# A change to a kernel

A Trainium2 kernel in raw Bass. Each change is traced through the code before it is run; then its result is given, and at the end why.

## The inputs

From the reference program:

~~~python
D_MODEL = 1024
BATCH = 1
SEQ = 256
DEPTH = 1
N_HEADS_ATTN = 8
HEAD_DIM = 64
ROPE_DIM = HEAD_DIM // 4
ROPE_THETA = 500000.0
N_HEADS_IDX = 8
IDX_DIM = 64
TOPK_MAX = 256
Q_BLOCK = 128
N_POOL_GROUPS = 4
POOL_GROUP_DIM = 64
POOL_WINDOWS = (2, 4, 8, 16)
N_MEM = 256
N_HEADS_MEM = 4
N_BRANCHES = 3
N_EXPERTS = 32
TOP_K = 4
D_EXPERT = D_MODEL
SWIGLU_ALPHA = 1.702
SWIGLU_LIMIT = 7.0
MOE_BLOCK = 128
EPS = 1e-6
ATTN_W = N_HEADS_ATTN * HEAD_DIM
POOL_W = N_POOL_GROUPS * POOL_GROUP_DIM
MEM_W = N_HEADS_MEM * HEAD_DIM
IDXQ_W = N_HEADS_IDX * IDX_DIM
IN_SPLITS = (ATTN_W, ATTN_W, ATTN_W, IDXQ_W, IDX_DIM, N_HEADS_IDX, POOL_W, MEM_W)
IN_W = sum(IN_SPLITS)
kernel_name = "hybrid_dsa_pool_memory_moe_block"
_drawn_inputs = setup_inputs
def setup_inputs(seed: int = 0) -> dict:
    key = jax.random.key(seed)
    ks = jax.random.split(key, 24)
    f32 = jnp.float32
    L = DEPTH
    def nrm(k, shape, fan_in):
        return jax.random.normal(k, shape, f32) * (fan_in ** -0.5)
    def gain(k, shape):
        return 1.0 + 0.05 * jax.random.normal(k, shape, f32)
    def bias(k, shape, s=0.02):
        return s * jax.random.normal(k, shape, f32)
    return {
        "x": jax.random.normal(ks[0], (BATCH, SEQ, D_MODEL), f32),
        "mem": jax.random.normal(ks[1], (BATCH, N_MEM, D_MODEL), f32),
        "norm_mix_g": gain(ks[2], (L, D_MODEL)),
        "w_in": nrm(ks[3], (L, D_MODEL, IN_W), D_MODEL),
        "w_gate": nrm(ks[4], (L, D_MODEL, N_BRANCHES * D_MODEL), D_MODEL),
        "b_gate": bias(ks[5], (L, N_BRANCHES * D_MODEL)),
        "w_proj_attn": nrm(ks[6], (L, ATTN_W, D_MODEL), ATTN_W),
        "w_proj_pool": nrm(ks[7], (L, POOL_W, D_MODEL), POOL_W),
        "w_proj_mem": nrm(ks[8], (L, MEM_W, D_MODEL), MEM_W),
        "pool_w_group": nrm(ks[9], (L, N_POOL_GROUPS, POOL_GROUP_DIM, POOL_GROUP_DIM), POOL_GROUP_DIM),
        "pool_scale": gain(ks[10], (L, POOL_W)),
        "mem_norm_g": gain(ks[11], (L, D_MODEL)),
        "w_mem_kv": nrm(ks[12], (L, D_MODEL, 2 * MEM_W), D_MODEL),
        "w_out": nrm(ks[13], (L, D_MODEL, D_MODEL), D_MODEL),
        "norm_ffn_g": gain(ks[14], (L, D_MODEL)),
        "w_router": nrm(ks[15], (L, D_MODEL, N_EXPERTS), D_MODEL),
        "b_router": bias(ks[16], (L, N_EXPERTS), 0.01),
        "w_up": nrm(ks[17], (L, N_EXPERTS, D_MODEL, 2 * D_EXPERT), D_MODEL),
        "b_up": bias(ks[18], (L, N_EXPERTS, 2 * D_EXPERT)),
        "w_down": nrm(ks[19], (L, N_EXPERTS, D_EXPERT, D_MODEL), D_EXPERT),
        "b_down": bias(ks[20], (L, N_EXPERTS, D_MODEL)),
        "norm_final_g": gain(ks[21], (D_MODEL,)),
    }
def setup_inputs(seed=0):
    import zlib
    import numpy as np
    out = dict(_drawn_inputs(seed))
    spreads = {}
    factors = {'b_gate': 3.714, 'mem_norm_g': 3.436, 'b_up': 5.587, 'b_down': 6.378}
    for name, (base, spread) in spreads.items():
        noise = np.random.default_rng([zlib.crc32(name.encode()), seed]).standard_normal(out[name].shape)
        drawn = base * np.exp(spread * noise) if base else spread * noise
        out[name] = __import__('jax').numpy.asarray(drawn.astype(out[name].dtype))
    for name, factor in factors.items():
        out[name] = (out[name] * factor).astype(out[name].dtype)
    return out
~~~

## The kernel

This version passes the check below. Parts that the changes do not touch are left out, as marked.

~~~python
from contextlib import ExitStack
import concourse.bass as bass
from concourse import mybir
F32 = mybir.dt.float32
BF16 = mybir.dt.bfloat16
F32R = mybir.dt.float32r
I32 = mybir.dt.int32
ALU = mybir.AluOpType
ACT = mybir.ActivationFunctionType
AX = mybir.AxisListType
P = 128
S = 256
B = S // P
D = 1024
KC = D // P
M = 256
HEADS = 8
IHEADS = 8
MHEADS = 4
MPAIRS = MHEADS // 2
PAIRS = (MHEADS + HEADS) // 2
HD = 64
ROPE = 16
HALF = ROPE // 2
TOPK = S // 4
G = 4
NE = 32
TOP = 4
FE = 1024
EPS = 1e-6
ALPHA = 1.702
LIMIT = 7.0
SLOTS = 64
MAX_ROUNDS = S // SLOTS
BIG = 3.0e38
TAKEN = -3.4e38
UNSEL = -1.0e30
C_Q, C_K, C_V, C_IQ, C_IK, C_IW, C_U, C_QM = 0, 512, 1024, 1536, 2048, 2112, 2120, 2376
IN_W = 2632
A_W = C_QM - C_IK
GB = 2 * KC + 2
G2 = GB + 3 * KC
N_CONST = 9
RING_SLOTS = 4
RS = 4096
FRONT = ["A", "IQ", "Q", "K", "V", "QM", "KV", "G0", "G1", "G2", "G3", "G4", "G5", "PA", "PPM", "O0", "O1"]
UP_W = 2 * FE
UP_CHUNKS = D // P
DOWN_W = 2 * D
DOWN_SLOTS = FE // P // 2
DOWN0 = UP_CHUNKS * UP_W
RING_W = DOWN0 + DOWN_SLOTS * DOWN_W
PIECE_W = 2 * UP_W
UP_PIECES = UP_CHUNKS // 2
DOWN_PIECES = DOWN_SLOTS // 2
PIECES = UP_PIECES + DOWN_PIECES
WSLOTS = 12
GROUP = 8
LOOP = 2
LOOPS = NE // LOOP
assert UP_W == DOWN_W and NE % GROUP == 0 and LOOP * PIECES == WSLOTS
UNITS = [(name, "rows", j) for name in ("A", "IQ", "Q", "K", "V") for j in range(KC // 2)]
UNITS += [("QM", "cols", c) for c in range(2)]
UNITS += [(f"G{g}", "cols", c) for g in range(6) for c in range(4)]
UNITS += [("P", "cols", f) for f in range(D // P)]
UNITS += [(f"O{hf}", "rows", j) for hf in range(2) for j in range(KC // 2)]
P_UNIT = UNITS.index(("P", "cols", 0))
O_UNIT = UNITS.index(("O0", "rows", 0))
assert FRONT.index("PPM") == FRONT.index("PA") + 1 and FRONT.index("PA") % RING_SLOTS < RING_SLOTS - 1
XE_BANK, PUT_BANK, ACT_BANK, DOWN_BANK, XET_BANK = 2, 5, 0, 5, 1
SUM_BANKS = (3, 4, 6, 7)
UNIT_SLOTS = 3
OUT_PLACES = (3, 1, 4)
assert (O_UNIT + 1) % UNIT_SLOTS == 1
UNIT_W = 1024
def psum_jobs():
    jobs = [("gains", "dve")]
    jobs += [(("xT", j), "dve") for j in range(4)]
    jobs += [(("A", b), "dve") for b in range(B)]
# ... lines 80 to 90 left out
    for m in range(PAIRS):
        jobs += [(("gate", 4 * m + i), "act") for i in range(2)]
        jobs += [(("pT", 2 * m + i), "act") for i in range(2)]
        if m + 1 < PAIRS:
            jobs += [(("sc", 2 * m + 2 + i), "act" if m + 1 < MPAIRS else "dve") for i in range(2)]
            jobs += [(("gate", 4 * m + 2 + i), "act") for i in range(2)] + [(("o", m), "dve")]
        else:
# ... lines 98 to 107 left out
JOBS = psum_jobs()
FILLED = {name: n + 1 for n, (name, _) in enumerate(JOBS)}
BANK = {name: n % 8 for n, (name, _) in enumerate(JOBS)}
OWNER = dict(JOBS)
EMPTIED = {}
# ... lines 113 to 118 left out
LAST_USE = {"KV": FILLED["vm"]}
LAST_SPLIT = {name: n + 1 for n, (name, _, _) in enumerate(UNITS)}
# ... lines 121 to 134 left out
def unit_place(u):
    return u % UNIT_SLOTS if u < O_UNIT else OUT_PLACES[(u - O_UNIT) % UNIT_SLOTS]
def hybrid_layer_kernel(nc, x, mem, w_in, w_gate, w_proj_attn, w_proj_pool, w_proj_mem, gains, pool_w_group,
# ... lines 138 to 140 left out
    with ctx:
        def sb(name, shape, dt=F32):
            return ctx.enter_context(nc.sbuf_tensor(name, shape, dt))
        def sem(name):
            return ctx.enter_context(nc.semaphore(name))
# ... lines 146 to 148 left out
        def unit_at(n, hi_at, lo_at):
            return [nc.alloc_sbuf_tensor_at(f"unit_{part}{n}", [P, UNIT_W], F32R, offset=o)
                    for part, o in (("hi", hi_at), ("lo", lo_at))]
# ... lines 152 to 160 left out
        def at(name, shape, offset, dt=F32):
            return nc.alloc_sbuf_tensor_at(name, shape, dt, offset=offset)
# ... lines 163 to 188 left out
        hot = at("hot", [P, SLOTS], memT_at + 4 * PIECE_W + 4 * B * SLOTS, BF16)
# ... lines 190 to 203 left out
        ident = sb("ident", [P, P])
        iota = sb("iota", [P, P])
        before = sb("before", [P, P], BF16)
# ... lines 207 to 225 left out
        def view(area, start, *dims):
            n = 1
            for d in dims:
                n *= d
            flat = area[:].rearrange("p a b -> p (a b)") if len(area.shape) == 3 else area[:]
            flat = flat[:, start:start + n]
            if len(dims) == 2:
                return flat.rearrange("p (a b) -> p a b", a=dims[0])
            if len(dims) == 3:
                return flat.rearrange("p (a b c) -> p a b c", a=dims[0], b=dims[1])
            return flat
# ... lines 237 to 268 left out
        b_part = misc[:, :].bitcast(BF16)
        wr_s = rope_t[:, :, :, :].rearrange("p a h r -> p (a h r)").rearrange("p (k e) -> p k e", e=NE)
        parts_T = view(gate_area, 2048, B, P)
        glu = view(gate_area, 2048, FE // 2)
        lin = view(gate_area, 2560, FE // 2)
        act_s = lin
        xeT = view(gate_area, 3072, KC // 2, P)
        actT = view(gate_area, 3584, KC // 2, P)
# ... lines 277 to 285 left out
        psum = ctx.enter_context(nc.psum_tensor("psum", [P, 8, 512], F32))
# ... lines 287 to 311 left out
        lin_ready = sem("lin_ready")
# ... lines 313 to 334 left out
        slots_ready = sem("slots_ready")
        put_ready = sem("put_ready")
        gathered = sem("gathered")
        xe_copied = sem("xe_copied")
        xe_turned = sem("xe_turned")
        xe_ready = sem("xe_ready")
        put_turned = sem("put_turned")
        putT_ready = sem("putT_ready")
        glu_done = sem("glu_done")
        up_done = sem("up_done")
        piece_used = sem("piece_used")
        glu_ready = sem("glu_ready")
        sig_ready = sem("sig_ready")
        act_ready = sem("act_ready")
        act_turned = sem("act_turned")
        actT_ready = sem("actT_ready")
        y_ready = sem("y_ready")
        put_done = sem("put_done")
        stored = sem("stored")
        block = ctx.enter_context(nc.Block())
        def ring_block(n, cols):
            s = (n % RING_SLOTS) * RS
            return ring[:, s:s + KC * cols].rearrange("p (k n) -> p k n", n=cols)
        def rows(w):
            return w.rearrange("(k p) n -> p k n", p=P)
        def unit_views(u):
            name, kind, j = UNITS[u]
            cols = {"A": A_W, "QM": 256, "P": D}.get(name, 512)
            w = ring_block(FRONT.index("PA" if name == "P" else name), cols)
            src = w[:, 2 * j:2 * j + 2, :] if kind == "rows" else w[:, :, j * P:(j + 1) * P]
            k, n = src.shape[1], src.shape[2]
            hi, lo = (buf[:, 0:k * n] for buf in unit_buf[unit_place(u)])
            return src, hi.rearrange("p (k n) -> p k n", n=n), lo.rearrange("p (k n) -> p k n", n=n)
        def block_arrived(eng, name):
            n = FRONT.index(name)
            eng.wait_ge(got_block[n % RING_SLOTS], 16 * (n // RING_SLOTS + 1))
            return n
        def both_arrived(eng):
            block_arrived(eng, "PA")
            n = FRONT.index("PPM")
            eng.wait_ge(got_block[n % RING_SLOTS], 16 * (n // RING_SLOTS + 2))
        def bank(name):
            return psum[:, BANK[name], :]
        def rounds_of(eng):
            return nc.values_load(rounds_i[0:1, 0:1], engines=[eng.engine], min_val=1, max_val=MAX_ROUNDS)
        @block.sync
        def _(sp):
# ... lines 382 to 392 left out
            def turn_bias():
                sp.wait_ge(bias_split, 1)
                for i in range(3):
                    for q in range(4):
                        rows_of, row = slice(NE * q, NE * (q + 1)), slice(NE * i, NE * (i + 1))
                        sp.dma_start(b_part[row, 512 * q:512 * q + 512], b_split[i][rows_of, 0:512])\
                          .then_inc(got_parts, 16)
                        sp.dma_start(b_part[row, UP_W + 256 * q:UP_W + 256 * q + 256], b_split[i][rows_of, 512:768])\
                          .then_inc(got_parts, 16)
# ... lines 402 to 427 left out
            def load(e, n, slot):
                if n < UP_PIECES:
                    src_w = w_up[bass.ds(e, 1), n, :, :].rearrange("a p n -> (a p) n")
                else:
                    src_w = w_down[bass.ds(e, 1), n - UP_PIECES, :, :].rearrange("a p n -> (a p) n")
                sp.dma_start(wslot[slot], src_w).then_inc(got_piece[slot], 16)
            last = {n % RING_SLOTS: name for n, name in enumerate(FRONT)}
            def load_over(name):
                for q in range(RING_SLOTS):
                    if last[q] == name:
                        load(0, q, q)
# ... lines 439 to 461 left out
            def load_loop(n, g):
                for m in range(WSLOTS):
                    sp.wait_ge(piece_used, n * WSLOTS + (m - WSLOTS + 1))
                    load(g * LOOP + m // PIECES, m % PIECES, m)
            with sp.Fori(1, LOOPS) as g:
# ... lines 467 to 469 left out
            with sp.If(rounds > 1):
                with sp.Fori(1, rounds) as r:
                    with sp.Fori(0, LOOPS) as g:
                        load_loop(r * LOOPS + g, g)
            sp.wait_ge(glu_done, NE * rounds)
            sp.dma_start(gf_bc, norm_final_g.to_broadcast([P, D])).then_inc(got_late, 16)
            for n in range(2 * B):
# ... lines 477 to 481 left out
        def _(pool):
            nc.gpsimd.memset(ones, 1.0).then_inc(ones_set, 1)
            for u in range(len(UNITS)):
                src, hi, lo = unit_views(u)
                pool.wait_ge(hi_ready, u + 1)
                nc.gpsimd.tensor_tensor(lo, src, hi.bitcast(F32), ALU.subtract).then_inc(lo_ready, 1)
        @block.scalar
        def _(act):
            own = [0]
            def link(ins):
                own[0] += 1
                ins.then_inc(act_own, 1)
                act.wait_ge(act_own, own[0])
            act.dma_start(ident[:], ident_c).then_inc(got_ident, 16)
            act.dma_start(graw[0:gains.shape[0], :], gains).then_inc(got_gains, 16)
            def squares_of(src, at, b, unused=None):
                return nc.scalar.activation(view(gate_area, 2048 + 1024 * b, D) if unused is None else unused, src[:, b, :],
                                            ACT.Square, accum_out=st[:, at + b:at + b + 1])
            def root(at):
                nc.scalar.activation(st[:, at + 4:at + 6], st[:, at:at + 2], ACT.Sqrt, bias=eps_s[:, 0:1],
                                     scale=1.0 / D).then_inc(squares, 1)
            def split(u):
# ... lines 504 to 513 left out
                src, hi, _ = unit_views(u)
                nc.scalar.activation(hi, src, ACT.Copy).then_inc(hi_ready, 1)
            act.wait_ge(got_eps, 1)
            nc.scalar.activation(warm[:], eps_s[:], ACT.Sqrt)
# ... lines 518 to 522 left out
            def empty(name):
                act.wait_ge(bank_filled, FILLED[name])
                return bank(name)
# ... lines 526 to 543 left out
            def copy(name, dst, part=None):
                t = empty(name)
                src_ap = t if part is None else part(t)
                nc.scalar.activation(dst, src_ap, ACT.Copy).then_inc(act_emptied, 1)
            def pair(t):
                return t.rearrange("p (c s) -> p c s", c=2)
# ... lines 550 to 592 left out
            def gate(m):
                t = empty(("gate", m))
                nc.scalar.activation(gates[:, m, :], t[:, 0:S], ACT.Tanh, bias=gate_b[:, m:m + 1], scale=0.5)\
                  .then_inc(act_emptied, 1)
                u = 22 + m + UNIT_SLOTS
                if u < len(UNITS):
                    split(u)
# ... lines 600 to 617 left out
            def copy_pT(n):
                t = empty(("pT", n))
                if n >= 2:
                    act.wait_ge(bank_filled, FILLED["o", n // 2 - 1])
                if n < MHEADS:
                    nc.scalar.activation(pT_s[:, n % 2, :], t, ACT.Copy).then_inc(act_emptied, 1)
                else:
                    nc.scalar.activation(pT_s[:, n % 2, 0:S + P], t[:, 0:S + P], ACT.Copy).then_inc(act_emptied, 1)
            act.wait_ge(dve_emptied, EMPTIED["mix"])
            exps(0)
# ... lines 628 to 649 left out
            def copy_x2T(b, hf):
                t = empty(("x2T", b, hf))
                nc.scalar.activation(x2T[:, 4 * hf:4 * hf + 4, b * P:(b + 1) * P],
                                     t.rearrange("p (k s) -> p k s", k=4), ACT.Copy).then_inc(act_emptied, 1)
            copy_x2T(0, 0)
            copy_x2T(1, 0)
# ... lines 656 to 663 left out
            for b in range(B):
                nc.scalar.activation(parts_T[:, b, :], empty(("part", b))[:, 0:P], ACT.Copy).then_inc(act_emptied, 1)
            act.wait_ge(sums_ready, 1)
            root(16)
# ... lines 668 to 670 left out
            ins.then_inc(route_exp, 1)
            def copy_gathered(i):
                act.wait_ge(gathered, i + 1)
                nc.scalar.activation(xe_s, psum[:, XE_BANK, :], ACT.Copy).then_inc(xe_copied, 1)
            copy_gathered(0)
            act.wait_ge(route_done, 1)
            rounds = rounds_of(act)
            with act.Fori(0, rounds) as r:
                with act.Fori(0, NE // GROUP) as g:
                    for u in range(GROUP):
                        e = g * GROUP + u
                        i = r * NE + e
                        act.wait_ge(glu_ready, i + 1)
                        nc.scalar.activation(psum[:, ACT_BANK, :], glu, ACT.Sigmoid, scale=ALPHA).then_inc(sig_ready, 1)
                        copy_gathered(i + 1)
                        act.wait_ge(put_turned, i + 1)
                        nc.scalar.activation(putT[:], psum[:, PUT_BANK, 0:B * P].rearrange("p (b c) -> p b c", b=B),
                                             ACT.Copy).then_inc(putT_ready, 1)
                        act.wait_ge(act_turned, i + 1)
                        nc.scalar.activation(actT, psum[:, ACT_BANK, :].rearrange("p (q c) -> p q c", c=P), ACT.Copy)\
                          .then_inc(actT_ready, 1)
            nc.scalar.activation(warm[:], eps_s[:], ACT.Sqrt)
            for b in range(B):
                act.wait_ge(put_done, 2 * (b + 1))
                both = psum[:, SUM_BANKS[2 * b]:SUM_BANKS[2 * b] + 2, :].rearrange("p a n -> p (a n)")
                nc.scalar.activation(view(gate_area, 0, D), both, ACT.Square,
                                     accum_out=st[:, 24 + b:25 + b]).then_inc(last_squares, 1)
                act.wait_ge(last_squares, b + 1)
                nc.scalar.activation(st[:, 28 + b:29 + b], st[:, 24 + b:25 + b], ACT.Sqrt, bias=eps_s[:, 0:1],
                                     scale=1.0 / D).then_inc(squares, 1)
        @block.vector
        def _(dve):
            own = [0]
            def link(ins):
                own[0] += 1
                ins.then_inc(dve_own, 1)
                dve.wait_ge(dve_own, own[0])
            nc.vector.memset(eps_s[:], EPS).then_inc(got_eps, 1)
            def inverse_rms(at, count):
                dve.wait_ge(squares, count)
                nc.vector.reciprocal(st[:, at + 6:at + 8], st[:, at + 4:at + 6]).then_inc(inverse, 1)
                dve.wait_ge(inverse, count)
            def scale_rows(dst, src, at, count):
                inverse_rms(at, count)
                for b in range(B):
                    nc.vector.tensor_scalar(dst[:, b, :], src[:, b, :], st[:, at + 6 + b:at + 7 + b], None, ALU.mult)\
                      .then_inc(scaled, 1)
            def empty(name):
                dve.wait_ge(bank_filled, FILLED[name])
                return bank(name)
# ... lines 721 to 744 left out
            def rotate(t, b, heads):
                v = t[:, b, :].rearrange("p (h d) -> p h d", h=heads)
                cc = rope[:, b:b + 1, 0:ROPE].to_broadcast([P, heads, ROPE])
                s1 = rope[:, b:b + 1, ROPE:ROPE + HALF].to_broadcast([P, heads, HALF])
                s2 = rope[:, b:b + 1, ROPE + HALF:2 * ROPE].to_broadcast([P, heads, HALF])
                c, s = rope_t[:, 0, 0:heads, :], rope_t[:, 1, 0:heads, :]
                nc.vector.tensor_tensor(c, v[:, :, 0:ROPE], cc, ALU.mult)
                nc.vector.tensor_tensor(s[:, :, 0:HALF], v[:, :, HALF:ROPE], s1, ALU.mult)
                link(nc.vector.tensor_tensor(s[:, :, HALF:ROPE], v[:, :, 0:HALF], s2, ALU.mult))
                nc.vector.tensor_tensor(v[:, :, 0:ROPE], c, s, ALU.add).then_inc(roped, 1)
                rotated[0] += 1
                dve.wait_ge(roped, rotated[0])
# ... lines 757 to 788 left out
            def take_top(b, first, n):
                cols = slice(b * P, P + b * S)
                for _ in range(first, first + n):
                    link(nc.vector.max(out=top8[:, b, :], in_=idx[:, cols]))
                    link(nc.vector.match_replace(out=idx[:, cols], in_to_replace=top8[:, b, :], in_values=idx[:, cols],
                                                 imm_value=TAKEN))
                if first + n == TOPK // 8:
                    link(nc.vector.tensor_scalar(bias[:, cols], idx[:, cols], (TAKEN - BIG) / 2, UNSEL, ALU.is_gt,
                                                 ALU.mult))
                    d = slice(2 * b * P, (2 * b + 1) * P)
                    link(nc.vector.tensor_tensor(bias[:, d], bias[:, d], causal[:], ALU.add))
# ... lines 800 to 811 left out
            def bias_parts():
                dve.wait_ge(got_bias, 8 * 16)
                nc.vector.tensor_copy(g2T[:], gT[:, G2:G2 + KC])
                link(nc.vector.tensor_copy(b_split[0], b_rows))
                link(nc.vector.tensor_tensor(b_rows, b_rows, b_split[0], ALU.subtract))
                link(nc.vector.tensor_copy(b_split[1], b_rows))
                link(nc.vector.tensor_tensor(b_rows, b_rows, b_split[1], ALU.subtract))
                nc.vector.tensor_copy(b_split[2], b_rows).then_inc(bias_split, 1)
                nc.vector.tensor_copy(before[:], before_f[:])
                nc.vector.memset(ones_b[:], 1.0)
                nc.vector.tensor_copy(expert_b[:], fold[0:96, :]).then_inc(parts_ready, 1)
# ... lines 823 to 842 left out
            def normalise(n):
                dve.wait_ge(exp_ready, n + 1)
                link(nc.vector.reciprocal(sm[:, n % 2, 4:6], sm[:, n % 2, 2:4]))
                for b in range(B):
                    w = M if n < MHEADS else P * (b + 1)
                    ins = nc.vector.tensor_scalar(p_s[:, n % 2, b * S:b * S + w], p_s[:, n % 2, b * S:b * S + w],
                                                  sm[:, n % 2, 4 + b:5 + b], None, ALU.mult)
                ins.then_inc(p_ready, 1)
            def take_o(m):
                t = empty(("o", m))
                name, c = ("mem", m) if m < MPAIRS else ("attn", m - MPAIRS)
                hi, lo = (y[:, c, :] for y in y_parts[name])
                link(nc.vector.tensor_copy(hi, t[:, 0:S]))
                nc.vector.tensor_tensor(lo, t[:, 0:S], hi.bitcast(F32), ALU.subtract).then_inc(dve_emptied, 1)
            bias_parts()
            for n in range(2):
# ... lines 859 to 861 left out
            for m in range(PAIRS):
# ... lines 863 to 868 left out
                if m == 3:
                    dve.wait_ge(got_router, 16)
                    gain = gT[:, G2:G2 + KC].rearrange("p (k o) -> p k o", o=1).to_broadcast([P, KC, NE])
                    nc.vector.tensor_tensor(wr_s, wr_s, gain, ALU.mult).then_inc(router_scaled, 1)
                    hi, lo = y_parts["pool"]
                    link(nc.vector.tensor_copy(hi, y_pool))
                    link(nc.vector.tensor_tensor(lo, y_pool, hi.bitcast(F32), ALU.subtract))
            dve.wait_ge(act_emptied, EMPTIED["gate", 3 * KC - 1])
            def take_merged_lo(f):
                dve.wait_ge(merged_hi_ready, f + 1)
                nc.vector.tensor_tensor(merged_lo[f], bank(("br", f, 0))[:, 0:S], merged_hi[:, f, :].bitcast(F32),
                                        ALU.subtract).then_inc(merged_lo_ready, 1)
            for f in range(KC):
# ... lines 882 to 890 left out
                link(ins)
                nc.vector.tensor_tensor(t[0], t[2], mix_t[:, 1, :], ALU.add).then_inc(merged_ready, 1)
                if f > 0:
                    take_merged_lo(f - 1)
            take_merged_lo(KC - 1)
            def residual(b, hf):
                t = empty(("out", b, hf))
                cols = slice(hf * 512, hf * 512 + 512)
                nc.vector.scalar_tensor_tensor(out=h_s[:, b, cols], in0=t, scalar=0.5, in1=h_s[:, b, cols],
                                               op0=ALU.mult, op1=ALU.add).then_inc(dve_emptied, 1)
                dve.wait_ge(dve_emptied, EMPTIED["out", b, hf])
            for b in range(B):
# ... lines 903 to 910 left out
            dve.wait_ge(first_squares, B)
            nc.vector.tensor_tensor(st[:, 16:18], st[:, 16:18], st[:, 18:20], ALU.add).then_inc(sums_ready, 1)
            inverse_rms(16, 3)
            t = empty("logits")
# ... lines 915 to 931 left out
            def gather_columns(e, n):
                if n is not None:
                    dve.wait_ge(gathered, n)
                for b in range(B):
                    ins = nc.vector.tensor_scalar(sel_slot[:, b, :], iota[:, 0:SLOTS], posm[:, b, bass.ds(e, 1)],
                                                  st[:, 22 + b:23 + b], ALU.is_equal, ALU.mult)
                ins.then_inc(slots_ready, 1)
            t = empty("pos")
            pos = t[:, 0:B * NE].rearrange("p (b e) -> p b e", b=B)
            nc.vector.scalar_tensor_tensor(out=posm[:, :, 0:NE], in0=pos, scalar=1.0, in1=sel[:], op0=ALU.add,
                                           op1=ALU.mult).then_inc(dve_emptied, 1)
            dve.wait_ge(dve_emptied, EMPTIED["pos"])
            gather_columns(0, None)
# ... lines 945 to 963 left out
            def scale_turned(n):
                dve.wait_ge(xe_turned, n + 1)
                gain = g2T[:].rearrange("p (h q o) -> p q h o", h=2, o=1).to_broadcast([P, KC // 2, 2, SLOTS])
                nc.vector.tensor_tensor(xeT.rearrange("p q (h c) -> p q h c", h=2),
                                        psum[:, XET_BANK, :].rearrange("p (q h c) -> p q h c", q=KC // 2, h=2), gain,
                                        ALU.mult).then_inc(xe_ready, 1)
            nc.vector.memset(putT[:], 0.0).then_inc(putT_ready, 1)
            scale_turned(0)
# ... lines 972 to 975 left out
            with dve.Fori(0, rounds) as r:
                with dve.Fori(0, NE // GROUP) as g:
                    for u in range(GROUP):
                        e = g * GROUP + u
                        i = r * NE + e
                        gather_columns(e + 1, i + 1)
                        for b in range(B):
                            nc.vector.tensor_scalar(put[:, b, :], iota[:], posm[:, b, bass.ds(e, 1)],
                                                    gts[:, b, bass.ds(e, 1)], ALU.is_equal, ALU.mult)
                        nc.vector.tensor_copy(hot[0:96, :], expert_b[:, bass.ds(e, 1)].to_broadcast([96, SLOTS]))\
                          .then_inc(put_ready, 1)
                        dve.wait_ge(glu_done, i + 1)
                        nc.vector.tensor_scalar(glu, psum[:, 0, :], LIMIT, None, ALU.min).then_inc(glu_ready, 1)
                        dve.wait_ge(up_done, i + 1)
                        nc.vector.tensor_scalar(lin, psum[:, 1, :], LIMIT, -LIMIT, ALU.min, ALU.max).then_inc(lin_ready, 1)
                        dve.wait_ge(lin_ready, 2 * i + 1)
                        nc.vector.scalar_tensor_tensor(out=lin, in0=lin, scalar=1.0, in1=glu, op0=ALU.add, op1=ALU.mult)\
                          .then_inc(lin_ready, 1)
                        dve.wait_ge(sig_ready, i + 1)
                        dve.wait_ge(lin_ready, 2 * i + 2)
                        nc.vector.tensor_tensor(act_s, lin, psum[:, ACT_BANK, :], ALU.mult).then_inc(act_ready, 1)
                        scale_turned(i + 1)
                        dve.wait_ge(piece_used, PIECES * (i + 1))
                        nc.vector.tensor_copy(y_s, psum[:, DOWN_BANK, :]).then_inc(y_ready, 1)
                nc.vector.tensor_scalar(posm[:], posm[:], -float(SLOTS), None, ALU.add).then_inc(dve_own, 1)
                dve.wait_ge(dve_own, link_base + r + 1)
            for b in range(B):
                dve.wait_ge(squares, 4 + b)
                nc.vector.reciprocal(st[:, 30 + b:31 + b], st[:, 28 + b:29 + b]).then_inc(inverse, 1)
                dve.wait_ge(inverse, 4 + b)
                dve.wait_ge(put_done, 2 * (b + 1))
                dve.wait_ge(got_late, 16)
                for hf in range(2):
                    cols = slice(hf * 512, hf * 512 + 512)
                    nc.vector.scalar_tensor_tensor(out=fin[:, b, cols], in0=psum[:, SUM_BANKS[2 * b + hf], :],
                                                   scalar=st[:, 30 + b:31 + b], in1=gf_bc[:, cols], op0=ALU.mult,
                                                   op1=ALU.mult).then_inc(g_final, 1)
        @block.tensor
        def _(pe):
            def fill(name):
                n = FILLED[name] - 1
                if n >= 8:
                    prev, who = JOBS[n - 8]
                    pe.wait_ge(emptied[who], EMPTIED[prev])
                return bank(name)
            def done(ins):
                ins.then_inc(bank_filled, 1)
            def keep_busy(t, count, tile=ident[:]):
                for _ in range(count):
                    nc.tensor.matmul(t[:, 3 * P:4 * P], tile, tile, start=True, stop=True)
# ... lines 1026 to 1032 left out
            def transposes(kind, src, count_sem, count):
                for j in range(4):
                    t = fill((kind, j))
                    for c in range(2):
                        k = 2 * j + c
                        for b in range(B):
                            if j == 0 and c == 0 and count_sem is not None:
                                pe.wait_ge(count_sem, count + b)
                            ins = nc.tensor.transpose(t[:, c * S + b * P:c * S + (b + 1) * P],
                                                      src[:, b, k * P:(k + 1) * P], ident[:])
                    done(ins)
# ... lines 1044 to 1046 left out
            def next_unit():
                u = n_unit[0]
                n_unit[0] += 1
                pe.wait_ge(lo_ready, u + 1)
                return unit_views(u)[1:]
            def three_passes(t, lhs, rhs, first, last):
                for n, (a, b) in enumerate(((0, 0), (0, 1), (1, 0))):
                    ins = nc.tensor.matmul(t, lhs[a], rhs[b], start=(first and n == 0), stop=(last and n == 2))
                return ins
# ... lines 1056 to 1089 left out
            def causal_scores(t, qt, kt):
                parts = (slice(0, HD), slice(HD, P))
                for i, part in enumerate(parts):
                    nc.tensor.matmul(t[i][:, 0:P], qt[part, 0:P], kt[part, 0:P], start=True, stop=True)
                for i, part in enumerate(parts):
                    done(nc.tensor.matmul(t[i][:, P:P + S], qt[part, P:S], kt[part, 0:S], start=True, stop=True))
# ... lines 1096 to 1115 left out
            def project_T(t, w, col0, rhs, chunks):
                for c in range(chunks):
                    for k in range(KC):
                        ins = nc.tensor.matmul(t[:, c * S:(c + 1) * S], w[:, k, col0 + c * P:col0 + (c + 1) * P],
                                               rhs[:, k, :], start=(k == 0), stop=(k == KC - 1))
                return ins
            def chunk_T(t, last_of_job):
                hi, lo = next_unit()
                for k in range(KC):
                    ins = three_passes(t, (hi[:, k, :], lo[:, k, :]), (xT_hi[:, k, :], xT_lo[:, k, :]), k == 0,
                                       k == KC - 1)
                ins.then_inc(bank_filled if last_of_job else unit_used, 1)
            t = fill("qmT")
            for c in range(2):
# ... lines 1130 to 1149 left out
            def scores(m):
                t = [fill(("sc", 2 * m + i)) for i in range(2)]
                if m < MPAIRS:
                    for b in range(B):
                        for i, part in enumerate((slice(0, HD), slice(HD, P))):
                            ins = nc.tensor.matmul(t[i][:, b * M:(b + 1) * M], qmT[part, m, b * P:(b + 1) * P],
                                                   kmT[part, m, :], start=True, stop=True)
                            if b == B - 1:
                                done(ins)
                else:
                    causal_scores(t, qT[:, m - MPAIRS, :], kT[:, m - MPAIRS, :])
            def turn_p(n):
                t = fill(("pT", n))
                pe.wait_ge(p_ready, n + 1)
                for s in range(2):
                    for b in range(B):
                        if n >= MHEADS and s > b:
                            continue
                        at = s * S + b * P if n < MHEADS or s == 0 else S
                        ins = nc.tensor.transpose(t[:, at:at + P], p_s[:, n % 2, b * S + s * P:b * S + (s + 1) * P],
                                                  ident[:])
                done(ins)
# ... lines 1172 to 1185 left out
            def gate(m):
                chunk_T(fill(("gate", m))[:, 0:S], True)
# ... lines 1188 to 1231 left out
            def turn_h(b, hf):
                t = fill(("x2T", b, hf))
                pe.wait_ge(dve_emptied, EMPTIED["out", b, hf])
                for c in range(4):
                    k = 4 * hf + c
                    ins = nc.tensor.transpose(t[:, c * P:(c + 1) * P], h_s[:, b, k * P:(k + 1) * P], ident[:])
                done(ins)
            def logit_parts(b, hf):
                pe.wait_ge(act_emptied, EMPTIED["x2T", b, hf])
                for q in range(4):
                    ins = nc.tensor.matmul(t_part[b][NE * q:NE * (q + 1), 0:P], wr_s[:, 4 * hf + q, :],
                                           x2T[:, 4 * hf + q, b * P:(b + 1) * P], start=(hf == 0), stop=(hf == 1))
                return ins
# ... lines 1245 to 1269 left out
            done(ins)
            def bank_free(n):
                last = [name for name, _ in JOBS if BANK[name] == n][-1]
                pe.wait_ge(emptied[OWNER[last]], EMPTIED[last])
            def begin_sum(b, hf):
                bank_free(SUM_BANKS[2 * b + hf])
                pe.wait_ge(dve_emptied, EMPTIED["out", b, hf])
                nc.tensor.matmul(psum[:, SUM_BANKS[2 * b + hf], :], ident[:], h_s[:, b, hf * 512:hf * 512 + 512],
                                 start=True, stop=False)
# ... lines 1279 to 1287 left out
            done(nc.tensor.matmul(t[:, 0:NE], ones_b[:], sel[:, 1, :], start=False, stop=True))
            def gather(n):
                pe.wait_ge(slots_ready, n + 1)
                for b in range(B):
                    for hf in range(2):
                        ins = nc.tensor.matmul(psum[hf * SLOTS:(hf + 1) * SLOTS, XE_BANK, :], sel_slot[:, b, :],
                                               h_s[:, b, hf * 512:hf * 512 + 512], start=(b == 0), stop=(b == B - 1))
                ins.then_inc(gathered, 1)
            def turn_gathered(n):
                pe.wait_ge(xe_copied, n + 1)
                for q in range(KC // 2):
                    ins = nc.tensor.transpose(psum[:, XET_BANK, q * P:(q + 1) * P], xe_s[:, q * P:(q + 1) * P], ident[:])
                ins.then_inc(xe_turned, 1)
            def put_back(n, last=False):
                pe.wait_ge(y_ready, n + 1)
                pe.wait_ge(putT_ready, n + 1)
                for j in range(4):
                    b, hf = j // 2, j % 2
                    part = slice(hf * SLOTS, (hf + 1) * SLOTS)
                    ins = nc.tensor.matmul(psum[:, SUM_BANKS[j], :], putT[part, b, :], y_s[part, :], start=False, stop=last)
                    if last:
                        ins.then_inc(put_done, 1)
            bank_free(XE_BANK)
            begin_sum(1, 0)
            gather(0)
            begin_sum(1, 1)
            bank_free(XET_BANK)
            turn_gathered(0)
            keep_busy(psum[:, XE_BANK, :], 3)
            pe.wait_ge(dve_emptied, EMPTIED["total"])
            pe.wait_ge(act_emptied, EMPTIED["x2T", 1, 1])
            pe.wait_ge(parts_ready, 1)
            pe.wait_ge(got_parts, 24 * 16)
            pe.wait_ge(route_done, 1)
            rounds = rounds_of(pe)
            def expert(i, m0, n_loop):
                def piece(n):
                    pe.wait_ge(got_piece[m0 + n], 16 * (n_loop + 1))
                    return wslot[m0 + n]
                pe.wait_ge(xe_ready, i + 1)
                tiles = ((0, 0), (SLOTS, 512))
                for k in range(UP_CHUNKS):
                    if k == 2:
                        put_back(i)
                    w = piece(k // 2)[:, k % 2 * UP_W:(k % 2 + 1) * UP_W]
                    for c in range(2):
                        for lo, col in tiles:
                            at = col + FE * c
                            lhsT = xeT[:, k % 4, (k // 4) * SLOTS:(k // 4 + 1) * SLOTS]
                            ins = nc.tensor.matmul(psum[lo:lo + SLOTS, c, :], lhsT, w[:, at:at + 512],
                                                   start=(k == 0), stop=False)
                        if k == UP_CHUNKS - 1:
                            if c == 1:
                                ins.then_inc(piece_used, 1)
                            else:
                                pe.wait_ge(put_ready, i + 1)
                            for lo, col in tiles:
                                at = col + FE * c
                                bias_ins = nc.tensor.matmul(psum[lo:lo + SLOTS, c, :], hot[0:96, :],
                                                            b_part[0:96, at:at + 512], start=False, stop=True)
                            bias_ins.then_inc(up_done if c == 1 else glu_done, 1)
                    if k % 2 == 1 and k < UP_CHUNKS - 1:
                        ins.then_inc(piece_used, 1)
                gather(i + 1)
                for b in range(B):
                    ins = nc.tensor.transpose(psum[:, PUT_BANK, b * P:(b + 1) * P], put[:, b, :], ident[:])
                ins.then_inc(put_turned, 1)
                pe.wait_ge(act_ready, i + 1)
                for q in range(KC // 2):
                    ins = nc.tensor.transpose(psum[:, ACT_BANK, q * P:(q + 1) * P], act_s[:, q * P:(q + 1) * P],
                                              ident[:])
                ins.then_inc(act_turned, 1)
                turn_gathered(i + 1)
                pe.wait_ge(actT_ready, i + 1)
                for j in range(DOWN_SLOTS):
                    w = piece(UP_PIECES + j // 2)[:, j % 2 * DOWN_W:(j % 2 + 1) * DOWN_W]
                    for t_ in range(2):
                        for c in range(2):
                            at = t_ * D + 512 * c
                            f = 2 * j + t_
                            lhsT = actT[:, f % 4, (f // 4) * SLOTS:(f // 4 + 1) * SLOTS]
                            ins = nc.tensor.matmul(psum[c * SLOTS:(c + 1) * SLOTS, DOWN_BANK, :], lhsT,
                                                   w[:, at:at + 512], start=(f == 0), stop=(f == KC - 1))
                    if j % 2 == 1:
                        ins.then_inc(piece_used, 1)
                    if j == 0:
                        for c in range(2):
                            at = UP_W + 512 * c
                            nc.tensor.matmul(psum[c * SLOTS:(c + 1) * SLOTS, DOWN_BANK, :], hot[0:96, :],
                                             b_part[0:96, at:at + 512], start=False, stop=False)
            with pe.Fori(0, rounds) as r:
                with pe.Fori(0, LOOPS) as g:
                    n_loop = r * LOOPS + g
                    for e in range(LOOP):
                        expert(n_loop * LOOP + e, e * PIECES, n_loop)
            put_back(NE * rounds, True)
def shape_constants():
    import numpy as np
    f = np.float32
    iota = np.tile(np.arange(1, SLOTS + 1, dtype=f), (P, P // SLOTS))
    before = np.triu(np.ones((P, P), f), 1)
# ... lines 1389 to 1395 left out
    for g, w in enumerate((2, 4, 8, 16)):
        lo = np.maximum(t + 1 - w, 0)
        inside = (t[:, None] >= lo[None, :]) & (t[:, None] <= t[None, :])
        pool[:, g, :] = inside / (t + 1 - lo)[None, :] - (t[:, None] == t[None, :])
    expert = np.tile(np.eye(NE, dtype=f), (P // NE, 1))
    return {"ident": np.eye(P, dtype=f), "iota": iota, "before": before, "causal": causal, "rope": rope,
            "pool": pool, "expert": expert}
_INS = ["x", "mem", "w_in", "w_gate", "w_proj_attn", "w_proj_pool", "w_proj_mem", "gains", "pool_w_group", "w_mem_kv",
        "w_out", "w_router", "b_router", "w_up", "b_up", "w_down", "b_down", "norm_final_g",
        "c_ident", "c_iota", "c_before", "c_causal", "c_rope", "c_pool", "c_expert"]
def kernel(**inputs):
# ... lines 1407 to 1415 left out
    up = data["w_up"].reshape(NE, UP_PIECES, 2, P, UP_W)
# ... lines 1417 to 1422 left out
    for name in _INS:
        a = data[name]
        arrays[f"in_{name}"] = a
        args.append(nc.dram_tensor(f"in_{name}", a.shape, mybir.dt.from_np(a.dtype), kind="ExternalInput").ap())
    args.append(nc.dram_tensor("out_0", (1, S, D), F32, kind="ExternalOutput").ap())
# ... lines 1428 to 1431 left out
~~~

## The check

Each version is built for the chip and then run in the instruction-level simulator with its race detector on. The run must end, and the outputs must be finite and agree with the reference within bounds. A version can fail by a data race, a semaphore race, a deadlock, NaN or inf, wrong values, a read of memory that it has not written, or a refusal by the build. The simulator fills memory that was never written with NaN and refuses most reads of bytes that still belong to an earlier tile.

## Change 1, to the kernel above

~~~diff
--- before.py
+++ after.py
@@ -67,7 +67,7 @@
 P_UNIT = UNITS.index(("P", "cols", 0))
 O_UNIT = UNITS.index(("O0", "rows", 0))
 assert FRONT.index("PPM") == FRONT.index("PA") + 1 and FRONT.index("PA") % RING_SLOTS < RING_SLOTS - 1
-XE_BANK, PUT_BANK, ACT_BANK, DOWN_BANK, XET_BANK = 2, 5, 0, 5, 1
+XE_BANK, PUT_BANK, ACT_BANK, DOWN_BANK, XET_BANK = 2, 5, 0, 5, 2
 SUM_BANKS = (3, 4, 6, 7)
 UNIT_SLOTS = 3
 OUT_PLACES = (3, 1, 4)
@@ -344,6 +344,7 @@
         up_done = sem("up_done")
         piece_used = sem("piece_used")
         glu_ready = sem("glu_ready")
+        gated = sem("gated")
         sig_ready = sem("sig_ready")
         act_ready = sem("act_ready")
         act_turned = sem("act_turned")
@@ -680,15 +681,18 @@
                     for u in range(GROUP):
                         e = g * GROUP + u
                         i = r * NE + e
+                        copy_gathered(i + 1)
                         act.wait_ge(glu_ready, i + 1)
                         nc.scalar.activation(psum[:, ACT_BANK, :], glu, ACT.Sigmoid, scale=ALPHA).then_inc(sig_ready, 1)
-                        copy_gathered(i + 1)
                         act.wait_ge(put_turned, i + 1)
                         nc.scalar.activation(putT[:], psum[:, PUT_BANK, 0:B * P].rearrange("p (b c) -> p b c", b=B),
                                              ACT.Copy).then_inc(putT_ready, 1)
-                        act.wait_ge(act_turned, i + 1)
-                        nc.scalar.activation(actT, psum[:, ACT_BANK, :].rearrange("p (q c) -> p q c", c=P), ACT.Copy)\
-                          .then_inc(actT_ready, 1)
+                        for half in range(2):
+                            qs = slice(2 * half, 2 * half + 2)
+                            act.wait_ge(act_turned, 2 * i + 1 + half)
+                            nc.scalar.activation(actT[:, qs, :],
+                                                 psum[:, half, 2 * P * half:2 * P * (half + 1)].rearrange("p (q c) -> p q c", c=P),
+                                                 ACT.Copy).then_inc(actT_ready, 1)
             nc.scalar.activation(warm[:], eps_s[:], ACT.Sqrt)
             for b in range(B):
                 act.wait_ge(put_done, 2 * (b + 1))
@@ -986,14 +990,18 @@
                           .then_inc(put_ready, 1)
                         dve.wait_ge(glu_done, i + 1)
                         nc.vector.tensor_scalar(glu, psum[:, 0, :], LIMIT, None, ALU.min).then_inc(glu_ready, 1)
+                        dve.wait_ge(sig_ready, i + 1)
+                        nc.vector.tensor_tensor(glu, glu, psum[:, ACT_BANK, :], ALU.mult).then_inc(gated, 1)
                         dve.wait_ge(up_done, i + 1)
-                        nc.vector.tensor_scalar(lin, psum[:, 1, :], LIMIT, -LIMIT, ALU.min, ALU.max).then_inc(lin_ready, 1)
-                        dve.wait_ge(lin_ready, 2 * i + 1)
-                        nc.vector.scalar_tensor_tensor(out=lin, in0=lin, scalar=1.0, in1=glu, op0=ALU.add, op1=ALU.mult)\
-                          .then_inc(lin_ready, 1)
-                        dve.wait_ge(sig_ready, i + 1)
-                        dve.wait_ge(lin_ready, 2 * i + 2)
-                        nc.vector.tensor_tensor(act_s, lin, psum[:, ACT_BANK, :], ALU.mult).then_inc(act_ready, 1)
+                        for half in range(2):
+                            cols = slice(half * (FE // 4), (half + 1) * (FE // 4))
+                            nc.vector.tensor_scalar(lin[:, cols], psum[:, 1, cols], LIMIT, -LIMIT, ALU.min, ALU.max)\
+                              .then_inc(lin_ready, 1)
+                            if half == 0:
+                                dve.wait_ge(gated, i + 1)
+                            dve.wait_ge(lin_ready, 2 * i + 1 + half)
+                            nc.vector.scalar_tensor_tensor(out=act_s[:, cols], in0=lin[:, cols], scalar=1.0,
+                                                           in1=glu[:, cols], op0=ALU.add, op1=ALU.mult).then_inc(act_ready, 1)
                         scale_turned(i + 1)
                         dve.wait_ge(piece_used, PIECES * (i + 1))
                         nc.vector.tensor_copy(y_s, psum[:, DOWN_BANK, :]).then_inc(y_ready, 1)
@@ -1311,9 +1319,9 @@
             begin_sum(1, 0)
             gather(0)
             begin_sum(1, 1)
-            bank_free(XET_BANK)
+            bank_free(1)
             turn_gathered(0)
-            keep_busy(psum[:, XE_BANK, :], 3)
+            keep_busy(psum[:, 1, :], 3)
             pe.wait_ge(dve_emptied, EMPTIED["total"])
             pe.wait_ge(act_emptied, EMPTIED["x2T", 1, 1])
             pe.wait_ge(parts_ready, 1)
@@ -1326,55 +1334,65 @@
                     return wslot[m0 + n]
                 pe.wait_ge(xe_ready, i + 1)
                 tiles = ((0, 0), (SLOTS, 512))
-                for k in range(UP_CHUNKS):
-                    if k == 2:
+                def up(w, k, c, start):
+                    lhsT = xeT[:, k % 4, (k // 4) * SLOTS:(k // 4 + 1) * SLOTS]
+                    for lo, col in tiles:
+                        at = k % 2 * UP_W + col + FE * c
+                        ins = nc.tensor.matmul(psum[lo:lo + SLOTS, c, :], lhsT, w[:, at:at + 512], start=start, stop=False)
+                    return ins
+                for n in range(UP_PIECES - 1):
+                    if n == 1:
                         put_back(i)
-                    w = piece(k // 2)[:, k % 2 * UP_W:(k % 2 + 1) * UP_W]
-                    for c in range(2):
-                        for lo, col in tiles:
-                            at = col + FE * c
-                            lhsT = xeT[:, k % 4, (k // 4) * SLOTS:(k // 4 + 1) * SLOTS]
-                            ins = nc.tensor.matmul(psum[lo:lo + SLOTS, c, :], lhsT, w[:, at:at + 512],
-                                                   start=(k == 0), stop=False)
-                        if k == UP_CHUNKS - 1:
-                            if c == 1:
-                                ins.then_inc(piece_used, 1)
-                            else:
-                                pe.wait_ge(put_ready, i + 1)
-                            for lo, col in tiles:
-                                at = col + FE * c
-                                bias_ins = nc.tensor.matmul(psum[lo:lo + SLOTS, c, :], hot[0:96, :],
-                                                            b_part[0:96, at:at + 512], start=False, stop=True)
-                            bias_ins.then_inc(up_done if c == 1 else glu_done, 1)
-                    if k % 2 == 1 and k < UP_CHUNKS - 1:
+                    if n == 2:
+                        gather(i + 1)
+                    w = piece(n)
+                    for k in (2 * n, 2 * n + 1):
+                        for c in range(2):
+                            ins = up(w, k, c, k == 0)
+                    ins.then_inc(piece_used, 1)
+                w = piece(UP_PIECES - 1)
+                for c in range(2):
+                    for k in (UP_CHUNKS - 2, UP_CHUNKS - 1):
+                        ins = up(w, k, c, False)
+                    if c == 1:
                         ins.then_inc(piece_used, 1)
-                gather(i + 1)
+                    else:
+                        pe.wait_ge(put_ready, i + 1)
+                    for lo, col in tiles:
+                        at = col + FE * c
+                        bias_ins = nc.tensor.matmul(psum[lo:lo + SLOTS, c, :], hot[0:96, :], b_part[0:96, at:at + 512],
+                                                    start=False, stop=True)
+                    bias_ins.then_inc(up_done if c == 1 else glu_done, 1)
                 for b in range(B):
                     ins = nc.tensor.transpose(psum[:, PUT_BANK, b * P:(b + 1) * P], put[:, b, :], ident[:])
                 ins.then_inc(put_turned, 1)
-                pe.wait_ge(act_ready, i + 1)
-                for q in range(KC // 2):
-                    ins = nc.tensor.transpose(psum[:, ACT_BANK, q * P:(q + 1) * P], act_s[:, q * P:(q + 1) * P],
-                                              ident[:])
-                ins.then_inc(act_turned, 1)
+                def turn_act(half):
+                    pe.wait_ge(act_ready, 2 * i + 1 + half)
+                    for q in (2 * half, 2 * half + 1):
+                        ins = nc.tensor.transpose(psum[:, half, q * P:(q + 1) * P], act_s[:, q * P:(q + 1) * P],
+                                                  ident[:])
+                    ins.then_inc(act_turned, 1)
+                turn_act(0)
                 turn_gathered(i + 1)
-                pe.wait_ge(actT_ready, i + 1)
-                for j in range(DOWN_SLOTS):
-                    w = piece(UP_PIECES + j // 2)[:, j % 2 * DOWN_W:(j % 2 + 1) * DOWN_W]
-                    for t_ in range(2):
+                pe.wait_ge(actT_ready, 2 * i + 1)
+                for n in range(DOWN_PIECES):
+                    w = piece(UP_PIECES + n)
+                    for q in range(4):
+                        if n == 0 and q == 1:
+                            turn_act(1)
+                        if n == 0 and q == 2:
+                            pe.wait_ge(actT_ready, 2 * i + 2)
                         for c in range(2):
-                            at = t_ * D + 512 * c
-                            f = 2 * j + t_
-                            lhsT = actT[:, f % 4, (f // 4) * SLOTS:(f // 4 + 1) * SLOTS]
-                            ins = nc.tensor.matmul(psum[c * SLOTS:(c + 1) * SLOTS, DOWN_BANK, :], lhsT,
-                                                   w[:, at:at + 512], start=(f == 0), stop=(f == KC - 1))
-                    if j % 2 == 1:
-                        ins.then_inc(piece_used, 1)
-                    if j == 0:
-                        for c in range(2):
-                            at = UP_W + 512 * c
-                            nc.tensor.matmul(psum[c * SLOTS:(c + 1) * SLOTS, DOWN_BANK, :], hot[0:96, :],
-                                             b_part[0:96, at:at + 512], start=False, stop=False)
+                            at = q * D + 512 * c
+                            ins = nc.tensor.matmul(psum[c * SLOTS:(c + 1) * SLOTS, DOWN_BANK, :],
+                                                   actT[:, q, n * SLOTS:(n + 1) * SLOTS], w[:, at:at + 512],
+                                                   start=(n == 0 and q == 0), stop=(n == DOWN_PIECES - 1 and q == 3))
+                        if n == 0 and q == 1:
+                            for c in range(2):
+                                at = UP_W + 512 * c
+                                nc.tensor.matmul(psum[c * SLOTS:(c + 1) * SLOTS, DOWN_BANK, :], hot[0:96, :],
+                                                 b_part[0:96, at:at + 512], start=False, stop=False)
+                    ins.then_inc(piece_used, 1)
             with pe.Fori(0, rounds) as r:
                 with pe.Fori(0, LOOPS) as g:
                     n_loop = r * LOOPS + g
~~~

### Trace

1. Hunks in order:
   - `XET_BANK` goes from 1 to 2, equal to `XE_BANK`.
   - A semaphore `gated` is added.
   - ACT: `copy_gathered(i + 1)` moves ahead of the sigmoid. The `actT` copy splits into two halves, from bank 0 columns 0:256 and bank 1 columns 256:512, using `act_turned` and `actT_ready` twice per expert.
   - DVE: `glu` is multiplied by the sigmoid in place. The clamp and product run in halves, with `lin_ready` and `act_ready` incremented twice each.
   - PE prologue: `bank_free(1)`, and `keep_busy` on bank 1.
   - PE expert: up loops by piece, `gather(i + 1)` at n == 2, `turn_act` in halves, down loops by piece with `turn_act(1)` inside.

2. Does bank 2 hold both gathered and turned rows safely in the prologue? `gather(0)` writes it, ACT copies it to `xe_s` and sets `xe_copied` to 1. `turn_gathered(0)` waits for 1 before it overwrites the bank. `scale_turned(0)` waits for `xe_turned` 1. `keep_busy` now writes bank 1, which `bank_free(1)` released, so the DVE read of bank 2 has no PE partner there.

3. Bank 2 in the loop, i = 0: the expert waits `xe_ready` 1, so the DVE read has ended before `gather(1)` at n == 2. `copy_gathered(1)` waits `gathered` 2, and `turn_gathered(1)` waits `xe_copied` 2. `scale_turned(1)` waits `xe_turned` 2 and raises `xe_ready` to 2, which expert 1 waits for. At i = 31 the same chain uses 32 and 33. `xe_s` is rewritten only after `gathered` i+2. That increment follows `turn_gathered(i)` on PE, whose matmuls complete in order, as the Trainium skill's TensorE page states.

4. Does the early gather find its inputs? It waits `slots_ready` i+2, which `gather_columns(e + 1, i + 1)` raises first in the DVE body, before `glu_done`. That call waits `gathered` i+1, from the previous expert. The final call reads column NE of `posm`, as it did. No cycle appears.

5. Can ACT hang by taking `copy_gathered(i + 1)` first? PE reaches that gather after `put_back(i)`, which needs `putT_ready` i+1 and `y_ready` i+1. With the initial `memset(putT[:], 0.0)` counted, the former comes from ACT trip i-1. The initial `y_ready` increment is not among the printed lines, but its threshold is unchanged. The up c = 0 part needs `put_ready`, which does not depend on ACT of trip i. Hence no hang.

6. `glu` in place: DVE writes `glu` with `glu_ready`, ACT waits i+1, reads it and writes bank 0. DVE waits `sig_ready` i+1 before `tensor_tensor(glu, glu, psum[:, ACT_BANK, :])`. That chain orders both the read after the first write and ACT's read before the overwrite. The instruction has one PSUM input and one SBUF input, which is legal.

7. DVE halves at i = 0: clamp 0 makes `lin_ready` 1, then waits for `gated` 1 and `lin_ready` 1, then the product makes `act_ready` 1. Clamp 1 makes 2, waits 2, product makes `act_ready` 2. At i = 5 the values are 11 and 12, and at i = 31 they are 63 and 64. Both `glu` halves are covered by `gated`. Value: (clamp(lin)+1) * (glu * sigmoid), the same product reassociated. `act_s` aliases `lin`, but half 1 writes columns 256:512 while PE may read only 0:256.

8. Banks 0 and 1 as transpose targets: `turn_act(0)` writes bank 0 after `act_ready` 2i+1. This follows `gated` i+1, hence DVE's bank 0 read and ACT's sigmoid write. DVE may still read bank 1 then, a different bank. `turn_act(1)` writes bank 1 after `act_ready` 2i+2, after the clamp 1 read. ACT may read bank 0 at that time, again a different bank. The Trainium skill's PSUM page makes collision a matter of bank and quadrant, so neither overlap collides.

9. Does the next expert overwrite a bank still read by ACT? PE waits `actT_ready` 2i+2 at n == 0, q == 2. ACT issues the halves in order, so both copies have ended before expert i+1 starts on banks 0 and 1.

10. `actT` halves: ACT reads `psum[:, half, 2 * P * half:2 * P * (half + 1)]`. Half 1 gives 256:512, exactly where q = 2, 3 were written. Down q = 0 and 1 use half 0 after `actT_ready` 2i+1; q = 2 and 3 follow 2i+2. ACT writing q 2:4 is disjoint from PE reading q 0:2. Overwriting old `actT` waits on `act_turned`, after the previous downs in PE order.

11. Can `turn_act(1)` inside the down work hang? It waits only for DVE's second product, which needs `up_done` and `gated`; both precede it. DVE then blocks in `scale_turned(i + 1)`, but `turn_gathered(i + 1)` was issued before. ACT waits `put_turned` first, raised before `turn_act(0)`.

12. Bank 5: the put transposes follow `put_back(i)`, whose `y_ready` wait ended DVE's old read. ACT's `putT` copy precedes its half 0 copy in a strict FIFO, and PE waits `actT_ready` 2i+1 before the first down matmul. DVE reads bank 5 after `piece_used` 6(i+1). `putT` is overwritten after `put_turned`, hence after `put_back(i)`.

13. Up arithmetic: the old slice base k%2*2048 is now in `at`. Pieces 0 to 2 cover k 0 to 5, and the last covers k 6, 7 per c. Start is only at k == 0, in each bank and each 64-partition tile; bias closes each sum. `piece_used` gets 3 + 1. The c == 1 increment sits on k = 7, after all reads of that piece.

14. Down arithmetic: f = 4n + q. The old offset (j%2)*2048 + t_*1024 equals q*1024, and `f // 4` equals n. Start is at f = 0 and stop at f = 7. Bias lands after f = 1, without start. The `turn_act(1)` writes go to bank 1, outside the bank 5 group. `piece_used` gets 2, total 6 = PIECES.

15. Could the moved work outlive a buffer? `load_loop` waits on `piece_used`, whose order is intact. `sp.wait_ge(glu_done, NE * rounds)` releases the `gf_bc` load, and k = 6, c = 1 now runs after `glu_done`. It reads `xeT` and the same piece that k = 7, c = 1 already read after it, though in the piece's other half. Where `gf_bc` lies is left out, so no fault is shown there. `xe_s` placement is also left out; its new earlier write still follows `put_back(i)` on PE, and its old write already overlapped `lin` and `glu`.

16. The riskiest new accesses are the bank 2 reuse, closed by `pe.wait_ge(xe_copied, n + 1)` with `pe.wait_ge(xe_ready, i + 1)`, and the bank 1 transpose, closed by `pe.wait_ge(act_ready, 2 * i + 1 + half)`. Counts, offsets and accumulation flags agree. The remaining doubt is hidden placement. The forecast is a pass.

Verdict before the run: it passes the check (chance of passing: 91 in 100).

### Result

The version passed the check. It also gave the right result on a Trainium2 chip.

## Why change 1 passed

A near version failed with a data race:

~~~text
PsumBankConflict: PSUM bank conflict (core 0): PE WRITE(psum) and the earlier DVE READ(psum) both use PSUM bank 1, partitions 0-31, and nothing orders them: the earlier instruction is DVE instruction #321 and engine PE is only synchronized with DVE instructions through #320.
Prior Instruction I-1867 : DVE TensorScalarPtr out=[dt.float32@gate_area_60_set+2816:[[6144, 128], [1, 256]]] in=[dt.float32@psum_set+768:[[4096, 128], [1, 256]], 7, -7] op0=AluOpType.min reverse0=False op1=AluOpType.max reverse1=False apply_transpose=False is_tensor_scalar_addr=False is_scalar_tensor_tensor=False is_tensor_tensor_scan=False negate_second_output=False  update:S[lin_ready]++1
[cut]
~~~

From that version to this one:

~~~diff
--- before.py
+++ after.py
@@ -68,5 +68,5 @@
 O_UNIT = UNITS.index(("O0", "rows", 0))
 assert FRONT.index("PPM") == FRONT.index("PA") + 1 and FRONT.index("PA") % RING_SLOTS < RING_SLOTS - 1
-XE_BANK, PUT_BANK, ACT_BANK, DOWN_BANK, XET_BANK = 2, 5, 0, 5, 1
+XE_BANK, PUT_BANK, ACT_BANK, DOWN_BANK, XET_BANK = 2, 5, 0, 5, 2
 SUM_BANKS = (3, 4, 6, 7)
 UNIT_SLOTS = 3
@@ -692,5 +692,5 @@
                             act.wait_ge(act_turned, 2 * i + 1 + half)
                             nc.scalar.activation(actT[:, qs, :],
-                                                 psum[:, ACT_BANK, 2 * P * half:2 * P * (half + 1)].rearrange("p (q c) -> p q c", c=P),
+                                                 psum[:, half, 2 * P * half:2 * P * (half + 1)].rearrange("p (q c) -> p q c", c=P),
                                                  ACT.Copy).then_inc(actT_ready, 1)
             nc.scalar.activation(warm[:], eps_s[:], ACT.Sqrt)
@@ -1320,7 +1320,7 @@
             gather(0)
             begin_sum(1, 1)
-            bank_free(XET_BANK)
+            bank_free(1)
             turn_gathered(0)
-            keep_busy(psum[:, XE_BANK, :], 3)
+            keep_busy(psum[:, 1, :], 3)
             pe.wait_ge(dve_emptied, EMPTIED["total"])
             pe.wait_ge(act_emptied, EMPTIED["x2T", 1, 1])
@@ -1370,5 +1370,5 @@
                     pe.wait_ge(act_ready, 2 * i + 1 + half)
                     for q in (2 * half, 2 * half + 1):
-                        ins = nc.tensor.transpose(psum[:, ACT_BANK, q * P:(q + 1) * P], act_s[:, q * P:(q + 1) * P],
+                        ins = nc.tensor.transpose(psum[:, half, q * P:(q + 1) * P], act_s[:, q * P:(q + 1) * P],
                                                   ident[:])
                     ins.then_inc(act_turned, 1)
~~~

The fragile place is between `turn_act(0)` and `turn_act(1)`. PE has then waited only for `act_ready` 2i+1, while DVE may still be running the second clamp, which reads `psum[:, 1, cols]` at columns 256:512. `turn_gathered(i + 1)` stands exactly there.

The near version had `XET_BANK` = 1. Its message names a DVE read at `psum_set+768`, that is 512 + 256, so bank 1, second half, with `update:S[lin_ready]++1`. PE is synchronized through DVE #320 and the clamp is #321. #320 is likely the first product, which increments `act_ready`. The PE write is not named, but in the near version `turn_act` writes bank 0 and the down matmuls write bank 5, so between the waits for `act_ready` 2i+1 and 2i+2 only the transposes of `turn_gathered` write bank 1.

Here `XET_BANK` is 2, so those writes miss bank 1. Bank 2 is ordered by `pe.wait_ge(xe_copied, n + 1)` after ACT's copy and by `pe.wait_ge(xe_ready, i + 1)` after DVE's scaling. The next PE write to bank 1 is `turn_act(1)`, after `act_ready` 2i+2 and so after clamp 1.

The kernel before the change kept bank 1 safely: one clamp read the whole bank, and `pe.wait_ge(act_ready, i + 1)` stood before `turn_gathered(i + 1)`.

The rule comes from the message (same bank and partitions, nothing orders them) and from the Trainium skill's PSUM page, which has such a collision raise a hardware error. The near version on a chip: not run.

The trace in hindsight. The forecast was right. Steps 3 and 8 decide it: bank 2 is ordered, and "DVE may still read bank 1" is seen between the two halves. The trace does not spell out that the move to bank 2 is what keeps `turn_gathered(i + 1)` off that clamp.

Step 8 is false in "ACT may read bank 0 at that time": before `turn_act(1)` PE has passed `pe.wait_ge(actT_ready, 2 * i + 1)`, so the half 0 copy has ended. Step 12 states that wait correctly.

Step 5 (the first `y_ready` increment) and step 15 (places of `gf_bc` and `xe_s`) rested on left-out lines. The passes in the simulator and on the chip show no fault there for this input. The counts 11 and 12, 63 and 64, and 6 pieces recount correctly.

To carry over. When a full-width PSUM read and its ready signal are split into halves, check each PE write placed between the two waits: the first half's signal does not cover the second half's read, and a collision goes by bank and quadrant, not by columns.
